# A change to a kernel

A Trainium2 kernel in raw Bass. Each change is traced through the code before it is run; then its result is given, and at the end why.

## The inputs

From the reference program:

~~~python
D_MODEL = 1024
BATCH = 1
SEQ = 1024
DEPTH = 2
MIX_WIDTH = D_MODEL
GROUP_WIDTH = MIX_WIDTH // 4
SSD_HEAD_DIM = 64
SSD_HEADS = GROUP_WIDTH // SSD_HEAD_DIM
SSD_N_GROUPS = 2
SSD_STATE = 128
SSD_CONV = 4
SSD_CHUNK = 128
SSD_XBC = GROUP_WIDTH + 2 * SSD_N_GROUPS * SSD_STATE
RET_HEAD_DIM = 64
RET_HEADS = GROUP_WIDTH // RET_HEAD_DIM
RET_CHUNK = 128
ROPE_BASE = 10000.0
LRU_BLOCKS = 4
LRU_BLOCK_DIM = GROUP_WIDTH // LRU_BLOCKS
LRU_CONV = 4
LRU_C = 8.0
GLA_HEADS = 4
GLA_VAL_DIM = GROUP_WIDTH // GLA_HEADS
GLA_KEY_DIM = GLA_VAL_DIM // 2
GLA_GATE_RANK = 16
GLA_GATE_NORM = 16.0
GLA_CHUNK = 64
D_FF = -(-8 * D_MODEL // (3 * 256)) * 256
DEEPNORM_ALPHA = (2 * DEPTH) ** 0.25
DEEPNORM_BETA = (8 * DEPTH) ** -0.25
EPS = 1e-5
IN_WIDTH = sum(IN_SPLITS)
kernel_name = 'hybrid_ssd_retnet_rglru_gla_deepnorm_adaln'
~~~

The reference program's inputs, by name, type and shape:

~~~text
x: float32 [1, 1024, 1024]
c: float32 [1, 1024]
positions: int32 [1, 1024]
w_ada: float32 [2, 1024, 6144]
b_ada: float32 [2, 6144]
w_in: float32 [2, 1024, 3348]
ssd_conv_w: float32 [2, 4, 768]
ssd_conv_b: float32 [2, 768]
ssd_dt_bias: float32 [2, 4]
ssd_a_log: float32 [2, 4]
ssd_d: float32 [2, 4]
ssd_norm_w: float32 [2, 256]
ret_norm_w: float32 [2, 256]
lru_conv_w: float32 [2, 4, 256]
lru_conv_b: float32 [2, 256]
lru_wa: float32 [2, 4, 64, 64]
lru_ba: float32 [2, 256]
lru_wx: float32 [2, 4, 64, 64]
lru_bx: float32 [2, 256]
lru_lambda: float32 [2, 256]
gla_wg2: float32 [2, 16, 128]
gla_bg: float32 [2, 128]
gla_norm_w: float32 [2, 256]
w_out: float32 [2, 1024, 1024]
ln1_w: float32 [2, 1024]
ln1_b: float32 [2, 1024]
ffn_w_up: float32 [2, 1024, 5632]
ffn_w_down: float32 [2, 2816, 1024]
ln2_w: float32 [2, 1024]
ln2_b: float32 [2, 1024]
~~~

## The kernel

This version passes the check below. Parts that the changes do not touch are left out, as marked.

~~~python
import math
from contextlib import ExitStack
import numpy as np
import concourse.bass as bass
import concourse.mybir as mybir
F32 = mybir.dt.float32
F32R = mybir.dt.float32r
I32 = mybir.dt.int32
ALU = mybir.AluOpType
ACT = mybir.ActivationFunctionType
P = 128
D = 1024
T = 1024
DEPTH = 2
KD = D // P
HALF = 512
GW = 256
CH = 128
NCH = T // CH
# ... lines 20 to 36 left out
ROWS = {}
# ... lines 38 to 81 left out
def mixer_order():
    order = [("params",), ("small", 0), ("small", 1)]
    def tile(t):
        group = [("proj", t, 0), ("proj", t, 1)]
        if t < ADA_PAIRS:
            group = [("ada_sum", t)] + group + [("ada", t)]
        return group
    def spread(units, steps):
        n, out = 0, []
# ... lines 91 to 97 stand in the diff
        order += tile(t)
        if t == 0:
# ... lines 100 to 127 stand in the diff
            "ssd_stats": 1, "ssd_norm": 2, "ret_stats": 1, "ret_norm": 8, "gla_stats": 1, "gla_norm": 4,
            "gla_gate": 2, "lru": 4}
# ... lines 130 to 137 left out
for _step in ORDER:
    MISC[_step] = _n
    _n += 0 if _step[0] in ("proj", "ada") else UNITS_OF.get(_step[0], 0)
# ... lines 141 to 151 left out
    def __init__(self, ctx, nc, name, layer, before=0, step=1):
        self.sem = ctx.enter_context(nc.semaphore(name))
        self.name, self.layer, self.before, self.step = name, layer, before, step
        self.counted = 0
        Signal.all.append(self)
    def inc(self, instruction, times=1):
        self.counted += times
        instruction.then_inc(self.sem, self.step)
    def at(self, l, n):
        return l * (self.layer * self.step) + n * self.step + self.before * self.step
def build(nc, a, out):
    Signal.all = []
    ctx = ExitStack()
    with ctx:
        KB = 1024
# ... lines 167 to 172 left out
        def place(name, shape, dt=F32, at=None):
            if at is None:
                at = region(4 * int(np.prod(shape[1:])))
            return nc.alloc_sbuf_tensor_at(name, shape, dt, offset=at)
# ... lines 177 to 184 left out
        X = region(32 * KB)
        Y = region(48 * KB)
        TMP = region(16 * KB)
        ax = place("ax", [P, KD, T], at=X)
        act_hi = place("act_hi", [P, PART, T], F32R, at=Y)
        act_lo = place("act_lo", [P, PART, T], F32R, at=Y + 24 * KB)
        x_rows = place("x_rows", [P, 8, D], at=Y)
        angle = place("angle", [P, 4, T], at=Y + 32 * KB)
        ga = place("ga", [P, 6, T], at=X)
        gb = place("gb", [P, 6, T], at=X + 24 * KB)
        y = place("y", [P, 8, T], at=Y + 16 * KB)
        cos_sin = place("cos_sin", [P, 2, T], at=Y + 32 * KB)
        small_hi = place("small_hi", [P, KD * 48 + 80], F32R, at=Y + 40 * KB)
        small_lo = place("small_lo", [P, KD * 48 + 80], F32R, at=Y + 42 * KB)
        tmp = place("tmp", [P, 8, HALF], at=TMP)
# ... lines 200 to 205 stand in the diff
        par = place("par", [P, N_ROWS])
        par_rows = place("par_rows", [N_ROWS, P])
# ... lines 208 to 216 left out
        head_par = place("head_par", [P, 14])
        columns = place("columns", [P, 5, 32])
        lru_col = place("lru_col", [P, 6, 2])
        stat = place("stat", [P, 4, 32])
        te = place("te", [P, 8])
        ring = [ctx.enter_context(nc.psum_tensor(f"ring{i}", [P, HALF], F32)) for i in range(4)]
        core = [ctx.enter_context(nc.psum_tensor(f"core{i}", [P, HALF], F32)) for i in range(4)]
        residual = nc.dram_tensor("residual", (KD, P, T), F32, kind="Internal").ap()
        rotary = nc.dram_tensor("rotary", (2, P, T), F32, kind="Internal").ap()
        def signal(name, layer, before=0, step=1):
            return Signal(ctx, nc, name, layer, before, step)
# ... lines 228 to 258 left out
        raw_copied = signal("raw_copied", 36)
        conv_tanh = signal("conv_tanh", 6)
# ... lines 261 to 269 stand in the diff
        norm_wide = signal("norm_wide", 2)
        lru_act = signal("lru_act", 6)
# ... lines 272 to 283 left out
        y_final = signal("y_final", 4)
        par_ready = signal("par_ready", 1)
# ... lines 286 to 295 stand in the diff
        norm_var = signal("norm_var", 3)
        norm_rstd = signal("norm_rstd", 3)
        lru_xr = signal("lru_xr", 2)
# ... lines 299 to 308 left out
        c_ready = signal("c_ready", 0, 1)
# ... lines 310 to 318 stand in the diff
            return const[rows, first:first + n]
        def col(name, i=0):
            first, _ = ROWS[name]
            return par[:, first + i:first + i + 1]
        ident, eps, one = cst("ident"), cst("eps"), cst("one")
        def chunk(c, n=CH):
            return slice(c * n, (c + 1) * n)
        def half_of(h):
            return slice(h * HALF, (h + 1) * HALF)
# ... lines 328 to 330 left out
        def copied_to(t):
            if t < 8:
                return ga[:, t - 2, :]
# ... lines 334 to 338 left out
        def copied_count(t):
            return 2 * copied_tiles.index(t) + 2
# ... lines 341 to 344 left out
        def _(sp):
# ... lines 346 to 361 left out
            with sp.Fori(0, DEPTH) as l:
# ... lines 363 to 369 left out
                def load_ada_pair(pair, layer, col0, times=1):
                    for q in range(2):
                        src = layer_of("w_ada", layer).rearrange("a m n -> (a m) n")[
                            512 * q:512 * q + 512, bass.ds(col0, 256)]
                        sp.wait_ge(ada_raw_free[q].sem, ada_raw_free[q].at(l, pair + (1 - q)))
# ... lines 375 to 435 left out
            sp.wait_ge(out_saved.sem, 16 * NCH)
        @block.gpsimd
        def _(pool):
# ... lines 439 to 443 left out
            with pool.Fori(0, DEPTH) as l:
# ... lines 445 to 450 left out
                def sum_ada(pair, times):
                    raw = ada_raw[0]
                    pool.wait_ge(ada_loaded[0].sem, ada_loaded[0].at(l, pair + 1))
# ... lines 454 to 457 left out
                    pool.wait_ge(ada_sum_used.sem, ada_sum_used.at(l, pair))
# ... lines 459 to 495 left out
        def _(pe):
# ... lines 497 to 526 left out
            with pe.Fori(0, DEPTH) as l:
# ... lines 528 to 541 left out
                for step in ORDER:
# ... lines 543 to 575 left out
                    elif kind == "dt":
                        pe.wait_ge(small_copied.sem, small_copied.at(l, 2))
                        ps = bank_of(step)
                        for c in range(NCH):
# ... lines 580 to 582 left out
                    elif kind == "dt_cum":
                        pe.wait_ge(dt_ready.sem, dt_ready.at(l, 1))
                        ps = bank_of(step)
                        unit_done.inc(pe.matmul(ps[:, 0:32], cst("causal"), columns[:, 1, :], start=True, stop=True))
                    elif kind == "rotate":
                        h = step[2]
# ... lines 589 to 597 stand in the diff
                        for g in range(2):
                            pe.matmul(b_g[:, chunk(g)], ga[:, 2 + g, chunk(n)], ga[:, 4 + g, chunk(n)],
                                      start=True, stop=True)
                        for hd in range(4):
# ... lines 602 to 620 stand in the diff
                        ps = bank_of(step)
                        if g == 0:
                            for c in range(NCH):
                                for j in range(2):
                                    last = pe.matmul(ps[:, c:c + 1], ga[:, 2 + j, chunk(c)], one,
                                                     start=(j == 0), stop=(j == 1))
                        else:
                            raw, sq = (gb[:, 4:6, :], gb[:, 0:2, :]) if g == 1 else (None, ga[:, 0:2, :])
                            for c in range(NCH):
                                for j in range(2):
                                    i = 4 * c + 2 * j
                                    last = pe.matmul(ps[:, i:i + 2], sq[:, j, chunk(c)], cst("head2"),
                                                     start=True, stop=True)
                                    if g == 1:
                                        last = pe.matmul(ps[:, 32 + i:32 + i + 2], raw[:, j, chunk(c)], cst("head2"),
                                                         start=True, stop=True)
                        unit_done.inc(last)
                    elif kind == "ssd_norm":
                        pe.wait_ge(norm_rstd.sem, norm_rstd.at(l, 1))
                        for h in range(2):
                            ps = bank_of(step, h)
                            for c in range(4):
                                last = pe.matmul(ps[:, chunk(c)], stat[:, 0, 4 * h + c:4 * h + c + 1].to_broadcast([P, P]),
                                                 ident, start=True, stop=True)
                            unit_done.inc(last)
                    elif kind in ("ret_norm", "gla_norm"):
                        g = 1 if kind == "ret_norm" else 2
                        pe.wait_ge(norm_wide.sem, norm_wide.at(l, g))
                        u = 0
                        for j in range(2):
                            for h in range(2):
                                for s in ((1, 0) if g == 1 else (0,)):
                                    ps = bank_of(step, u)
                                    for c in range(4):
                                        i = 4 * (4 * h + c) + 2 * j
                                        wide = wide_stat(g, s).rearrange("p j t -> p (j t)")
                                        last = pe.matmul(ps[:, chunk(c)], wide[:, 64 * i:64 * i + P], ident,
# ... lines 658 to 666 stand in the diff
                            transpose(core[2][:, chunk(2 + j)], gb[:, 4 + j, chunk(n)])
                        for j in range(2):
                            for i in range(2):
# ... lines 670 to 682 stand in the diff
                                hd = 2 * j + i
                                pe.matmul(o[64 * i:64 * i + 64], v[:, chunk(hd, 64)],
# ... lines 685 to 701 stand in the diff
                        for i in range(2):
                            last = pe.matmul(core[0][64 * i:64 * i + 64, 0:256],
# ... lines 704 to 730 stand in the diff
                        for h in range(2):
                            for m in range(2):
                                ps = bank_of(step, u)
                                unit_done.inc(pe.matmul(ps[:], lru_w[:, m, n, :], gb[:, 2 + n, half_of(h)],
# ... lines 735 to 806 left out
        def _(act):
            def f(out_, in_, func, **k):
                return act.activation(out_, in_, func, **k)
# ... lines 810 to 820 left out
            with act.Fori(0, DEPTH) as l:
                def wait(signal, n):
                    act.wait_ge(signal.sem, signal.at(l, n))
# ... lines 824 to 852 left out
                for step in ORDER:
# ... lines 854 to 876 left out
                    elif kind == "proj":
# ... lines 878 to 887 left out
                        elif n in gate_slot:
# ... lines 889 to 891 left out
                            gelu_sq.inc(f(tmp2k[4][:], ps[:], ACT.Square))
# ... lines 893 to 895 left out
                        else:
                            free(step, f(copied_to(n)[:, half_of(h)], ps[:], ACT.Copy))
                            raw_copied.inc(act.drain())
                        if h == 1:
                            weight_hi(n + 2, n % 2, n // 2 + 1)
# ... lines 901 to 921 stand in the diff
                                   (ga[:, 2:4, :], ga[:, 0:2, :]))[g]
# ... lines 923 to 927 left out
                        if g:
                            wait(norm_rstd, g + 1)
                            for i in ((0, 1) if g == 1 else (0,)):
# ... lines 931 to 945 stand in the diff
                        act.drain()
                        f(ga[:, 5, :], ga[:, 5, :], ACT.Exp, scale=-1.0)
                        act.drain()
                        gla_gate_act.inc(f(ga[:, 5, :], ga[:, 5, :], ACT.Ln, bias=one))
                        wait(gla_cum, 1)
# ... lines 951 to 966 stand in the diff
                        ba, bx = col("lru_ba", n), lru_col[:, 3, n:n + 1]
# ... lines 968 to 976 left out
                        lru_act.inc(f(e, e, ACT.Exp, scale=lru_col[:, 2, n:n + 1]))
# ... lines 978 to 1040 left out
        def _(dve):
            def tt(out_, a_, b_, op):
                return dve.tensor_tensor(out_, a_, b_, op)
# ... lines 1044 to 1046 left out
            def stt(out_, a_, s, b_, op0, op1):
                return dve.scalar_tensor_tensor(out=out_, in0=a_, scalar=s, in1=b_, op0=op0, op1=op1)
# ... lines 1049 to 1102 left out
            with dve.Fori(0, DEPTH) as l:
                def wait(signal, n):
                    dve.wait_ge(signal.sem, signal.at(l, n))
# ... lines 1106 to 1124 left out
                def convolve(out_, in_, weight, bias):
                    ts(out_, in_, weight(0), bias, ALU.mult, ALU.add)
                    for s in range(1, 4):
                        dve.drain()
                        last = stt(out_[:, s:T], in_[:, 0:T - s], weight(s), out_[:, s:T], ALU.mult, ALU.add)
                    return last
                gate_n = 0
                for step in ORDER:
# ... lines 1133 to 1190 left out
                    elif kind == "proj":
# ... lines 1192 to 1197 left out
                        elif n in gate_slot:
                            i = 2 * (n - 24) + h
                            ps, o, sq = ring[UNIT[step] % 4], y[:, gate_slot[n], half_of(h)], tmp2k[4]
                            wait(gelu_sq, i + 1)
                            ts(sq[:], sq[:], 0.044715, 1.0, ALU.mult, ALU.add)
# ... lines 1203 to 1205 left out
                            free(step, stt(o, o, 1.0, ps[:], ALU.add, ALU.mult))
                    elif kind == "conv":
                        wait(raw_copied, copied_count(n + 2))
                        conv_done.inc(convolve(conv_a[:], ga[:, n, :], lambda s: col("ssd_conv_w", 6 * (3 - s) + n),
                                               col("ssd_conv_b", n)))
                        wait(conv_tanh, n + 1)
                        stt(ga[:, n, :], conv_b[:], 1.0, conv_a[:], ALU.add, ALU.mult)
# ... lines 1213 to 1256 stand in the diff
                        norm_in.inc(dve.drain())
                        ps = products(step)
# ... lines 1259 to 1262 left out
                    elif kind == "ssd_norm":
                        for h in range(2):
                            ps = products(step, h)
                            for j in range(2):
                                o = y[:, j, half_of(h)]
                                last = stt(o, o, col("ssd_norm_w", j), ps[:], ALU.mult, ALU.mult)
                            free(step, last, h)
                        y_final.inc(dve.drain())
                    elif kind == "rotate":
# ... lines 1272 to 1275 left out
                        t_ = tmp2k[5]
                        o = gb[:, n, half_of(h)]
                        free(step, tt(t_[:], cos_sin[:, 1, half_of(h)], ps[:], ALU.mult))
                        tt(o, o, cos_sin[:, 0, half_of(h)], ALU.mult)
                        dve.drain()
                        rotate_lo.inc(tt(o, o, t_[:], ALU.add))
# ... lines 1282 to 1310 stand in the diff
                        dve.drain()
                        tt(stat[:, 2, :], stat[:, 1, :], stat[:, 1, :], ALU.mult)
                        dve.drain()
                        free(step, stt(stat[:, 0, :], ps[:, 0:32], 1 / 64, stat[:, 2, :], ALU.mult, ALU.subtract))
# ... lines 1315 to 1317 left out
                    elif kind == "ret_norm":
                        u = 0
                        for j in range(2):
                            for h in range(2):
                                o = gb[:, 4 + j, half_of(h)]
# ... lines 1323 to 1331 left out
                    elif kind == "gla_gate":
# ... lines 1333 to 1337 left out
                        stt(ga[:, 4, :], ga[:, 4, :], 0.0, ga[:, 5, :], ALU.min, ALU.subtract)
                        dve.drain()
                        dve.memset(ga[:, 5, :], 1.0)
                        dve.drain()
                        dve.memset(ga[:, 5, 0:T:64], 0.0)
                        dve.drain()
                        gla_cum.inc(dve.tensor_tensor_scan(ga[:, 4, :], ga[:, 5, :], ga[:, 4, :], 0.0, ALU.mult, ALU.add))
                        wait(gla_gate_act, 2)
                        wait(raw_copied, copied_count(19))
                        stt(ga[:, 0, :], ga[:, 0, :], 32 ** -0.5, ga[:, 5, :], ALU.mult, ALU.mult)
                        tt(ga[:, 1, :], ga[:, 1, :], ga[:, 4, :], ALU.mult)
                        dve.drain()
                        by = lambda t: t.rearrange("p (c t) -> p c t", t=64)
# ... lines 1351 to 1385 stand in the diff
                        norm_var.inc(dve.drain())
                        wait(norm_dev, 3)
                        norm_rstd.inc(dve.reciprocal(stat[:, 0, :], stat[:, 0, :]))
                    elif kind == "gla_norm":
                        u = 0
                        for j in range(2):
                            for h in range(2):
                                o = ga[:, 2 + j, half_of(h)]
                                ps = products(step, u)
                                free(step, stt(o, o, col("gla_norm_w", j), ps[:], ALU.mult, ALU.mult), u)
                                dve.drain()
# ... lines 1397 to 1406 stand in the diff
                        wait(lru_act, 3 * n + 2)
                        tt(xr, e, e, ALU.mult)
                        dve.drain()
                        lru_in.inc(stt(g, xr, 1.0, g, ALU.add, ALU.mult))
# ... lines 1411 to 1413 left out
                        lru_dve.inc(dve.tensor_tensor_scan(g, e, fi, 0.0, ALU.mult, ALU.add))
                for j in range(2):
                    stt(y[:, 4 + j, :], gb[:, j, :], 0.25, y[:, 4 + j, :], ALU.mult, ALU.mult)
# ... lines 1417 to 1506 left out
        wrong = [(s.name, s.layer, s.counted) for s in Signal.all if s.layer and s.layer != s.counted]
# ... lines 1508 to 1527 left out
~~~

## The check

Each version is built for the chip and then run in the instruction-level simulator with its race detector on. The run must end, and the outputs must be finite and agree with the reference within bounds. A version can fail by a data race, a semaphore race, a deadlock, NaN or inf, wrong values, a read of memory that it has not written, or a refusal by the build. The simulator fills memory that was never written with NaN and refuses most reads of bytes that still belong to an earlier tile. The race detector takes semaphore waits and drains, with what follows from them, as order. Queue order serves between TensorE's matmuls and transposes, except in the row-tile case below; on another engine it does not order a compute instruction's write after an earlier compute instruction's read, whatever the distance. It also counts as data races, when nothing orders them, two engines on one PSUM bank and 32-partition quadrant, reads included; two matmuls from different row tiles of one tiling mode into one bank and quadrant; and two Pool instructions in which different Q7 cores both read or both write the same 16 partitions, the cores being counted from each operand's start partition. A wait on an engine's compute instruction covers its earlier compute instructions. Most reads of SBUF or PSUM bytes last written under another tensor's name are refused, padding included.

## Change 1, to the kernel above

~~~diff
--- before.py
+++ after.py
@@ -91,7 +91,7 @@
         for i, u in enumerate(units):
             out.append(u)
             want = len(steps) * (i + 1) // len(units)
-            out += steps[n:want]
+            out += sum(steps[n:want], [])
             n = want
         return out
     for t in range(8):
@@ -100,28 +100,41 @@
             order += [("dt",), ("dt_cum",)]
         if 2 <= t:
             order.append(("conv", t - 2))
-    ssd = [("ssd_zero",)] + [(s, c) for c in range(NCH) for s in ("ssd_a", "ssd_b")] + [("ssd_stats",), ("ssd_norm",)]
+    def pipelined(name, last_kind=None):
+        groups = [[(name + "_zero",), (name + "_pre", 0), (name + "_mid", 0)]]
+        for c in range(NCH):
+            pre = [(name + "_pre", c + 1)] if c + 1 < NCH else []
+            mid = [(name + "_mid", c + 1)] if c + 1 < NCH else []
+            if last_kind:
+                groups += [[(name + "_b", c)], pre + mid, [(last_kind, c)]]
+            else:
+                groups += [pre, [(name + "_b", c)] + mid]
+        return groups
+    order += tile(8)
     units = []
-    for t in range(8, 16):
+    for t in range(9, 15):
         units += tile(t)
-        if 9 <= t <= 12:
+        if t <= 12:
             units += [("rotate", t - 9, 0), ("rotate", t - 9, 1)]
-    order += units[:4] + spread(units[4:], ssd)
-    ret = [("ret_zero",)] + [(s, c) for c in range(NCH) for s in ("ret_a", "ret_b")] + [("ret_stats",), ("ret_norm",)]
+    order += spread(units, pipelined("ssd"))
+    ret = pipelined("ret")
+    last = tile(15)
+    order += last[:2] + [("ssd_stats",)] + last[2:3] + [("ssd_norm",)] + last[3:] + ret[0]
     units = []
-    for t in range(16, 22):
+    for t in range(16, 21):
         units += tile(t)
-        if t == 19:
+        if t == 20:
             units += [("gla_gate",)]
-    order += spread(units, ret)
-    gla = [("gla_zero",)] + [(s, c) for c in range(NCH) for s in ("gla_a", "gla_b", "gla_c")]
+    order += spread(units, ret[1:])
+    gla = pipelined("gla", "gla_c")
+    last = tile(21)
+    order += last[:2] + [("ret_stats",)] + last[2:3] + [("ret_norm",)] + last[3:] + gla[0]
     units = []
-    for t in range(22, 26):
+    for t in range(22, 25):
         units += tile(t)
-        if t in (23, 24):
-            units += [("lru", t - 23)]
-    order += spread(units, gla)
-    order += [("gla_stats",), ("gla_norm",)]
+        units += {22: [("lru_conv", 0)], 23: [("lru", 0), ("lru_conv", 1)], 24: [("lru", 1)]}[t]
+    order += spread(units, gla[1:])
+    order += [("proj", 25, 0), ("gla_stats",), ("proj", 25, 1), ("gla_norm",)]
     return order
 ORDER = mixer_order()
 UNITS_OF = {"params": 1, "small": 1, "dt": 1, "dt_cum": 1, "proj": 1, "ada": 1, "rotate": 1,
@@ -200,6 +213,11 @@
         small = place("small", [48, T], at=TMP)
         tmp2k = [place(f"tmp2k{i}", [P, HALF], at=TMP + (4 + 2 * i) * KB) for i in range(6)]
         tmp1k = [place(f"tmp1k{i}", [P, 256], at=TMP + (4 + i) * KB) for i in range(12)]
+        gla_m = [tmp2k[1], place("gla_m1", [P, HALF], at=TMP)]
+        gla_v = [tmp1k[5], place("gla_v1", [P, 256], at=TMP + 3 * KB)]
+        gla_k = [tmp1k[4][:, 0:P], tmp1k[4][:, P:2 * P]]
+        gla_h = [tmp1k[6], tmp1k[7], tmp1k[10]]
+        gla_st = [tmp1k[11], place("gla_st1", [P, 256], at=TMP + 2 * KB)]
         conv_a = place("conv_a", [P, T], at=TMP + 4 * KB)
         conv_b = place("conv_b", [P, T], at=TMP + 8 * KB)
         const = place("consts", [P, N_CONST])
@@ -261,9 +279,11 @@
         small_copied = signal("small_copied", 2)
         par_copied = signal("par_copied", 1)
         dt_exp = signal("dt_exp", 1)
-        ssd_act = signal("ssd_act", 2 * NCH)
-        ret_act = signal("ret_act", 2 * NCH)
-        gla_act = signal("gla_act", 2 * NCH)
+        ssd_copied = signal("ssd_copied", NCH)
+        ssd_exp = signal("ssd_exp", NCH)
+        ret_v = signal("ret_v", NCH)
+        gla_kv = signal("gla_kv", NCH)
+        gla_out = signal("gla_out", NCH)
         gla_gate_act = signal("gla_gate_act", 2)
         norm_sq = signal("norm_sq", 3)
         norm_dev = signal("norm_dev", 3)
@@ -286,10 +306,16 @@
         conv_done = signal("conv_done", 6)
         dt_x = signal("dt_x", 1)
         dt_ready = signal("dt_ready", 1)
-        ssd_dve = signal("ssd_dve", 3 * NCH + 1)
+        ssd_exponents = signal("ssd_exponents", NCH)
+        ssd_banks_read = signal("ssd_banks_read", NCH)
+        ssd_operands = signal("ssd_operands", NCH)
+        ssd_state = signal("ssd_state", NCH + 1)
         rotate_lo = signal("rotated", 8)
-        ret_dve = signal("ret_dve", 2 * NCH + 1)
-        gla_dve = signal("gla_dve", 3 * NCH + 1)
+        ret_operands = signal("ret_operands", NCH)
+        ret_state = signal("ret_state", NCH + 1)
+        gla_zeroed = signal("gla_zeroed", 1)
+        gla_masked = signal("gla_masked", NCH)
+        gla_state = signal("gla_state", NCH)
         gla_gate_x = signal("gla_gate_x", 1)
         gla_cum = signal("gla_cum", 1)
         norm_in = signal("norm_in", 1)
@@ -310,9 +336,13 @@
         mod_first = signal("mod_first", 0, 1)
         angle_ready = signal("angle_ready", 0, 1)
         rotary_made = signal("rotary_made", 0, 1)
-        ssd_pe = signal("ssd_pe", 2 * NCH)
-        ret_pe = signal("ret_pe", 2 * NCH)
-        gla_pe = signal("gla_pe", 3 * NCH)
+        ssd_pre_done = signal("ssd_pre_done", NCH)
+        ssd_b_done = signal("ssd_b_done", NCH)
+        ret_pre_done = signal("ret_pre_done", NCH)
+        ret_b_done = signal("ret_b_done", NCH)
+        gla_pre_done = signal("gla_pre_done", NCH)
+        gla_b_done = signal("gla_b_done", NCH)
+        gla_c_done = signal("gla_c_done", NCH)
         out_saved = signal("out_saved", 0, 8, 16)
         def cst(name, rows=slice(None)):
             first, n = CONST[name]
@@ -589,9 +619,12 @@
                         pe.wait_ge(raw_copied.sem, raw_copied.at(l, copied_count(8 + n) - 1 + h))
                         ps = bank_of(step)
                         unit_done.inc(pe.matmul(ps[:], cst("perm"), gb[:, n, half_of(h)], start=True, stop=True))
-                    elif kind == "ssd_a":
-                        pe.wait_ge(ssd_dve.sem, ssd_dve.at(l, 3 * n + 1))
-                        b_cum, b_g, b_t, b_y = core
+                    elif kind == "ssd_pre":
+                        if n == 0:
+                            pe.wait_ge(ssd_state.sem, ssd_state.at(l, 1))
+                        else:
+                            pe.wait_ge(ssd_banks_read.sem, ssd_banks_read.at(l, n))
+                        b_cum, b_g, b_t, _ = core
                         for j in range(2):
                             transpose(b_t[:, chunk(j)], ga[:, j, chunk(n)])
                             transpose(b_t[:, chunk(2 + j)], ga[:, 2 + j, chunk(n)])
@@ -602,19 +635,20 @@
                             i = 4 * n + hd
                             last = pe.matmul(b_cum[:, chunk(hd)], columns[:, 1, i:i + 1].to_broadcast([P, P]),
                                              cst("causal"), start=True, stop=True)
-                        ssd_pe.inc(last)
+                        ssd_pre_done.inc(last)
                     elif kind == "ssd_b":
                         ed, ec, v, v2, bt, hs = tmp2k[0], tmp2k[1], tmp1k[5], tmp1k[6], tmp1k[7], tmp1k[8]
-                        pe.wait_ge(ssd_dve.sem, ssd_dve.at(l, 3 * n + 3))
+                        pe.wait_ge(ssd_operands.sem, ssd_operands.at(l, n + 1))
+                        pe.wait_ge(ssd_state.sem, ssd_state.at(l, n + 1))
                         for hd in range(4):
                             j, i = divmod(hd, 2)
-                            o = core[3][64 * i:64 * i + 64, 256 * (n % 2) + P * j:256 * (n % 2) + P * j + P]
+                            o = core[3][64 * i:64 * i + 64, chunk(j)]
                             pe.matmul(o, v[:, chunk(hd, 64)], ed[:, chunk(hd)], start=True, stop=False)
                             pe.matmul(o, hs[:, chunk(hd, 64)], ec[:, chunk(hd)], start=False, stop=True)
                         for g in range(2):
-                            last = pe.matmul(core[1][:, 256 + P * g:256 + P * g + P], bt[:, chunk(g)],
+                            last = pe.matmul(core[3][:, chunk(2 + g)], bt[:, chunk(g)],
                                              v2[:, chunk(g)], start=True, stop=True)
-                        ssd_pe.inc(last)
+                        ssd_b_done.inc(last)
                     elif kind in ("ssd_stats", "ret_stats", "gla_stats"):
                         g = ("ssd_stats", "ret_stats", "gla_stats").index(kind)
                         pe.wait_ge(norm_sq.sem, norm_sq.at(l, g + 1))
@@ -658,9 +692,11 @@
                                                          start=True, stop=True)
                                     unit_done.inc(last)
                                     u += 1
-                    elif kind == "ret_a":
-                        pe.wait_ge(ret_dve.sem, ret_dve.at(l, 2 * n + 1))
-                        if n == 0:
+                    elif kind == "ret_pre":
+                        if n:
+                            pe.wait_ge(ret_operands.sem, ret_operands.at(l, n))
+                        else:
+                            pe.wait_ge(ret_state.sem, ret_state.at(l, 1))
                             pe.wait_ge(raw_copied.sem, raw_copied.at(l, copied_count(13)))
                         for j in range(2):
                             transpose(core[2][:, chunk(j)], gb[:, 2 + j, chunk(n)])
@@ -670,13 +706,13 @@
                                 r = slice(64 * i, 64 * i + 64)
                                 last = pe.matmul(core[i][:, chunk(j)], gb[r, 2 + j, chunk(n)], gb[r, j, chunk(n)],
                                                  start=True, stop=True)
-                        ret_pe.inc(last)
+                        ret_pre_done.inc(last)
                     elif kind == "ret_b":
                         m, kt, v, qg, hs = tmp2k[0], tmp1k[2], tmp1k[3], tmp1k[4], tmp1k[6]
-                        pe.wait_ge(ret_act.sem, ret_act.at(l, 2 * n + 1))
-                        pe.wait_ge(ret_dve.sem, ret_dve.at(l, 2 * n + 2))
+                        pe.wait_ge(ret_operands.sem, ret_operands.at(l, n + 1))
+                        pe.wait_ge(ret_state.sem, ret_state.at(l, n + 1))
                         for j in range(2):
-                            o = core[3][:, 256 * (n % 2) + P * j:256 * (n % 2) + P * j + P]
+                            o = core[3][:, chunk(j)]
                             pe.matmul(o, hs[:, chunk(j)], qg[:, chunk(j)], start=True, stop=False,
                                       skip_group_check=True)
                             for i in range(2):
@@ -685,17 +721,21 @@
                                           m[:, chunk(hd)], start=False, stop=True,
                                           skip_group_check=True)
                         for j in range(2):
-                            last = pe.matmul(core[1][:, 256 + P * j:256 + P * j + P], kt[:, chunk(j)], v[:, chunk(j)],
+                            last = pe.matmul(core[3][:, chunk(2 + j)], kt[:, chunk(j)], v[:, chunk(j)],
                                              start=True, stop=True)
-                        ret_pe.inc(last)
+                        ret_b_done.inc(last)
                     elif kind == "gla_gate":
                         pe.wait_ge(lru_w_loaded.sem, lru_w_loaded.at(l, 9))
                         for h in range(2):
                             ps = bank_of(step, h)
                             unit_done.inc(pe.matmul(ps[:], gate_w[:], small[0:16, half_of(h)], start=True, stop=True))
-                    elif kind == "gla_a":
+                    elif kind == "gla_pre":
                         qz = tmp2k[0]
-                        pe.wait_ge(gla_dve.sem, gla_dve.at(l, 3 * n + 2))
+                        if n:
+                            pe.wait_ge(gla_masked.sem, gla_masked.at(l, n))
+                            pe.wait_ge(gla_kv.sem, gla_kv.at(l, n))
+                        else:
+                            pe.wait_ge(gla_zeroed.sem, gla_zeroed.at(l, 1))
                         transpose(core[2][:, 0:P], ga[:, 4, chunk(n)])
                         for j in range(2):
                             transpose(core[2][:, chunk(1 + j)], ga[:, 2 + j, chunk(n)])
@@ -704,27 +744,33 @@
                                              ga[:, 1, P * n + 64 * i:P * n + 64 * i + 64],
                                              qz[:].rearrange("p (h t) -> p h t", h=4)[:, :, chunk(i, 64)],
                                              start=True, stop=True)
-                        gla_pe.inc(last)
-                    elif kind in ("gla_b", "gla_c"):
-                        m2, kt, v, hs = tmp2k[1], tmp1k[4], tmp1k[5], tmp1k[6]
-                        i = 0 if kind == "gla_b" else 1
-                        r = slice(64 * i, 64 * i + 64)
-                        outs = (core[3], core[1])
-                        if i == 0:
-                            pe.wait_ge(gla_act.sem, gla_act.at(l, 2 * n + 1))
-                            pe.wait_ge(gla_dve.sem, gla_dve.at(l, 3 * n + 3))
-                            for j in range(2):
-                                for s in range(2):
-                                    hd = 2 * j + s
-                                    pe.matmul(outs[j][64 * s:64 * s + 64, 0:P], v[:, chunk(hd, 64)], m2[:, chunk(hd)],
-                                              start=True, stop=False, skip_group_check=True)
-                        else:
-                            pe.wait_ge(gla_dve.sem, gla_dve.at(l, 3 * n + 4))
+                        gla_pre_done.inc(last)
+                    elif kind == "gla_b":
+                        pe.wait_ge(gla_kv.sem, gla_kv.at(l, n + 1))
+                        if n:
+                            pe.wait_ge(gla_state.sem, gla_state.at(l, n))
+                        for i in range(2):
+                            r = slice(64 * i, 64 * i + 64)
+                            last = pe.matmul(core[1][:, chunk(i, 256)], gla_k[n % 2][r, :], gla_v[n % 2][r, :],
+                                             start=True, stop=True)
+                        gla_b_done.inc(last)
+                    elif kind == "gla_c":
+                        pe.wait_ge(gla_masked.sem, gla_masked.at(l, n + 1))
+                        pe.wait_ge(gla_state.sem, gla_state.at(l, n + 1))
+                        if n:
+                            pe.wait_ge(gla_out.sem, gla_out.at(l, n))
                         for j in range(2):
-                            pe.matmul(outs[j][:, r], hs[:, chunk(j)], ga[:, 0, P * n + 64 * i:P * n + 64 * i + 64],
-                                      start=False, stop=True, skip_group_check=True)
-                        o = core[0][:, 256:512] if i == 0 else core[2][:, 0:256]
-                        gla_pe.inc(pe.matmul(o, kt[r, 0:P], v[r, :], start=True, stop=True))
+                            o = core[3][:, chunk(j)]
+                            for i in range(2):
+                                pe.matmul(o[:, chunk(i, 64)], gla_h[(2 * n + i) % 3][:, chunk(j)],
+                                          ga[:, 0, P * n + 64 * i:P * n + 64 * i + 64],
+                                          start=True, stop=False, skip_group_check=True)
+                            for i in range(2):
+                                hd = 2 * j + i
+                                last = pe.matmul(o[64 * i:64 * i + 64], gla_v[n % 2][:, chunk(hd, 64)],
+                                                 gla_m[n % 2][:, chunk(hd)], start=False, stop=True,
+                                                 skip_group_check=True)
+                        gla_c_done.inc(last)
                     elif kind == "lru":
                         pe.wait_ge(lru_xr.sem, lru_xr.at(l, n + 1))
                         u = 0
@@ -901,21 +947,25 @@
                     elif kind == "conv":
                         wait(conv_done, n + 1)
                         conv_tanh.inc(f(conv_b[:], conv_a[:], ACT.Tanh))
-                    elif kind == "ssd_a":
+                    elif kind == "ssd_mid":
                         ed, ec, bt = tmp2k[0], tmp2k[1], tmp1k[7]
                         if n == 0:
-                            wait(ssd_dve, 1)
-                        wait(ssd_pe, 2 * n + 1)
+                            wait(ssd_state, 1)
+                        else:
+                            wait(ssd_b_done, n)
+                        wait(ssd_pre_done, n + 1)
                         f(bt[:], core[2][:, 256:512], ACT.Copy)
-                        ssd_act.inc(f(ec[:], core[0][:], ACT.Exp))
-                        wait(ssd_dve, 3 * n + 2)
+                        ssd_copied.inc(f(ec[:], core[0][:], ACT.Exp))
+                        wait(ssd_exponents, n + 1)
                         f(ed[:], ed[:], ACT.Exp)
                         f(te[:], te[:], ACT.Exp)
-                        ssd_act.inc(act.drain())
+                        ssd_exp.inc(act.drain())
                     elif kind in ("ssd_stats", "ret_stats", "gla_stats"):
                         g = ("ssd_stats", "ret_stats", "gla_stats").index(kind)
                         if g == 0:
                             wait(norm_in, 1)
+                        elif g == 1:
+                            wait(ret_state, NCH + 1)
                         else:
                             act.drain()
                         raw, sq = ((y[:, 0:2, :], ga[:, 2:4, :]), (gb[:, 4:6, :], gb[:, 0:2, :]),
@@ -931,15 +981,11 @@
                                 last = f(wide_stat(g, i).rearrange("p j (c f) -> p (j c) f", f=64),
                                          stat[:, i, :].unsqueeze(2).to_broadcast([P, 32, 64]), ACT.Copy)
                             norm_wide.inc(last)
-                    elif kind == "ret_a":
-                        wait(ret_pe, 2 * n + 1)
-                        ret_act.inc(f(tmp1k[3][:], core[2][:, 256:512], ACT.Copy))
-                    elif kind == "ret_b":
-                        wait(ret_pe, 2 * n + 2)
-                        for j in range(2):
-                            last = f(gb[:, 4 + j, chunk(n)], core[3][:, 256 * (n % 2) + P * j:256 * (n % 2) + P * j + P],
-                                     ACT.Copy)
-                        ret_act.inc(last)
+                    elif kind == "ret_mid":
+                        if n:
+                            wait(ret_b_done, n)
+                        wait(ret_pre_done, n + 1)
+                        ret_v.inc(f(tmp1k[3][:], core[2][:, 256:512], ACT.Copy))
                     elif kind == "gla_gate":
                         wait(gla_gate_x, 1)
                         f(ga[:, 5, :], ga[:, 4, :], ACT.Abs)
@@ -951,16 +997,16 @@
                         f(ga[:, 5, :], ga[:, 4, :], ACT.Exp, scale=1 / 16)
                         act.drain()
                         gla_gate_act.inc(f(ga[:, 4, :], ga[:, 4, :], ACT.Exp, scale=-1 / 16))
-                    elif kind == "gla_a":
-                        kt, v = tmp1k[4], tmp1k[5]
-                        wait(gla_pe, 3 * n + 1)
-                        f(kt[:, 0:P], core[2][:, 0:P], ACT.Copy)
-                        gla_act.inc(f(v[:], core[2][:, P:3 * P], ACT.Copy))
+                    elif kind == "gla_mid":
+                        if n >= 2:
+                            wait(gla_c_done, n - 1)
+                        wait(gla_pre_done, n + 1)
+                        f(gla_k[n % 2], core[2][:, 0:P], ACT.Copy)
+                        gla_kv.inc(f(gla_v[n % 2][:], core[2][:, P:3 * P], ACT.Copy))
                     elif kind == "gla_c":
-                        wait(gla_pe, 3 * n + 3)
-                        for j in range(2):
-                            last = f(ga[:, 2 + j, chunk(n)], (core[3], core[1])[j][:, 0:P], ACT.Copy)
-                        gla_act.inc(last)
+                        wait(gla_c_done, n + 1)
+                        gla_out.inc(f(ga[:, 2:4, chunk(n)], core[3][:, 0:256].rearrange("p (j t) -> p j t", j=2),
+                                      ACT.Copy))
                     elif kind == "lru":
                         e, g = gb[:, 4, :], gb[:, n, :]
                         fi = gb[:, 5, :]
@@ -1213,44 +1259,44 @@
                         dve.drain()
                     elif kind == "ssd_zero":
                         dve.memset(tmp1k[8][:], 0.0)
-                        ssd_dve.inc(dve.drain())
-                    elif kind == "ssd_a":
+                        ssd_state.inc(dve.drain())
+                    elif kind == "ssd_mid":
                         ed, ec, g, v, v2 = tmp2k[0], tmp2k[1], tmp1k[4], tmp1k[5], tmp1k[6]
-                        wait(ssd_act, 2 * n + 1)
                         by_head = lambda t, m: t.rearrange("p (h m) -> p h m", m=m)
                         cums = by_head(core[0][:], P)
+                        wait(ssd_pre_done, n + 1)
+                        tt(by_head(g[:], P), by_head(core[1][:, 0:256], P),
+                           cst("causal").unsqueeze(1).to_broadcast([P, 2, P]), ALU.mult)
+                        wait(ssd_copied, n + 1)
                         for hd in range(4):
                             ts(ed[:, chunk(hd)], core[0][:, chunk(hd)], columns[:, 2, 4 * n + hd:4 * n + hd + 1], 0.0,
                                ALU.subtract, ALU.min)
                         dve.tensor_copy(te[:, 4:8], cums[:, :, P - 1])
                         tt(te[:, 0:4], cums[:, :, P - 1], columns[:, 2, 4 * n:4 * n + 4], ALU.subtract)
-                        ssd_dve.inc(dve.drain())
-                        tt(by_head(g[:], P), by_head(core[1][:, 0:256], P),
-                           cst("causal").unsqueeze(1).to_broadcast([P, 2, P]), ALU.mult)
+                        ssd_exponents.inc(dve.drain())
                         dt4 = columns[:, 0, 4 * n:4 * n + 4].unsqueeze(2).to_broadcast([P, 4, 64])
                         tt(by_head(v[:], 64), by_head(core[2][:, 0:256], 64), dt4, ALU.mult)
-                        dve.drain()
-                        wait(ssd_act, 2 * n + 2)
-                        pair = lambda t: t.rearrange("p (g i m) -> p g i m", g=2, i=2)
+                        ssd_banks_read.inc(dve.drain())
                         for gr in range(2):
-                            o = ed[:, 256 * gr:256 * gr + 256].rearrange("p (i m) -> p i m", i=2)
+                            o = ec[:, chunk(gr, 256)].rearrange("p (i m) -> p i m", i=2)
+                            tt(o, o, ga[:, 4 + gr, chunk(n)].unsqueeze(1).to_broadcast([P, 2, P]), ALU.mult)
+                        wait(ssd_exp, n + 1)
+                        for gr in range(2):
+                            o = ed[:, chunk(gr, 256)].rearrange("p (i m) -> p i m", i=2)
                             tt(o, o, g[:, chunk(gr)].unsqueeze(1).to_broadcast([P, 2, P]), ALU.mult)
-                            o = ec[:, 256 * gr:256 * gr + 256].rearrange("p (i m) -> p i m", i=2)
-                            tt(o, o, ga[:, 4 + gr, chunk(n)].unsqueeze(1).to_broadcast([P, 2, P]), ALU.mult)
                         tt(by_head(v2[:], 64), by_head(v[:], 64), te[:, 0:4].unsqueeze(2).to_broadcast([P, 4, 64]),
                            ALU.mult)
-                        ssd_dve.inc(dve.drain())
+                        ssd_operands.inc(dve.drain())
                     elif kind == "ssd_b":
                         hs = tmp1k[8][:].rearrange("p (h m) -> p h m", m=64)
-                        wait(ssd_pe, 2 * n + 2)
+                        wait(ssd_b_done, n + 1)
+                        tt(hs, hs, te[:, 4:8].unsqueeze(2).to_broadcast([P, 4, 64]), ALU.mult)
+                        dve.drain()
+                        tt(tmp1k[8][:], tmp1k[8][:], core[3][:, 256:512], ALU.add)
                         for j in range(2):
                             o = ga[:, j, chunk(n)]
-                            stt(o, o, head_par[:, 12 + j:13 + j],
-                                core[3][:, 256 * (n % 2) + P * j:256 * (n % 2) + P * j + P], ALU.mult, ALU.add)
-                        tt(hs, hs, te[:, 4:8].unsqueeze(2).to_broadcast([P, 4, 64]), ALU.mult)
-                        dve.drain()
-                        tt(tmp1k[8][:], tmp1k[8][:], core[1][:, 256:512], ALU.add)
-                        ssd_dve.inc(dve.drain())
+                            stt(o, o, head_par[:, 12 + j:13 + j], core[3][:, chunk(j)], ALU.mult, ALU.add)
+                        ssd_state.inc(dve.drain())
                     elif kind == "ssd_stats":
                         for j in range(2):
                             tt(y[:, j, :], y[:, j, :], ga[:, j, :], ALU.mult)
@@ -1282,29 +1328,31 @@
                         dve.drain()
                     elif kind == "ret_zero":
                         dve.memset(tmp1k[6][:], 0.0)
-                        ret_dve.inc(dve.drain())
-                    elif kind == "ret_a":
+                        ret_state.inc(dve.drain())
+                    elif kind == "ret_mid":
                         m, kt, qg = tmp2k[0], tmp1k[2], tmp1k[4]
-                        wait(ret_act, 2 * n + 1)
                         by = lambda t, w: t.rearrange("p (h m) -> p h m", m=w)
+                        tt(by(qg[:], P), gb[:, 0:2, chunk(n)], by(cst("ret_in"), P), ALU.mult)
+                        wait(ret_pre_done, n + 1)
                         for i in range(2):
                             tt(by(m[:], P)[:, i::2, :], by(core[i][:, 0:256], P), by(cst("ret_decay"), P)[:, i::2, :],
                                ALU.mult)
+                        wait(ret_v, n + 1)
                         tt(by(kt[:], 64), by(core[2][:, 0:256], 64), cst("ret_end").unsqueeze(2).to_broadcast([P, 4, 64]),
                            ALU.mult)
-                        tt(by(qg[:], P), gb[:, 0:2, chunk(n)], by(cst("ret_in"), P), ALU.mult)
-                        ret_dve.inc(dve.drain())
+                        ret_operands.inc(dve.drain())
                     elif kind == "ret_b":
                         st, hs = tmp1k[5], tmp1k[6]
-                        wait(ret_pe, 2 * n + 2)
+                        wait(ret_b_done, n + 1)
                         by = lambda t, w: t.rearrange("p (h m) -> p h m", m=w)
-                        tt(by(st[:], P), by(core[1][:, 256:512], P), cst("block2").unsqueeze(1).to_broadcast([P, 2, P]),
+                        tt(by(st[:], P), by(core[3][:, 256:512], P), cst("block2").unsqueeze(1).to_broadcast([P, 2, P]),
                            ALU.mult)
+                        dve.tensor_copy(gb[:, 4:6, chunk(n)], by(core[3][:, 0:256], P))
                         dve.drain()
                         for j in range(2):
                             stt(hs[:, chunk(j)], hs[:, chunk(j)], cst("ret_chunk")[:, j:j + 1], st[:, chunk(j)],
                                 ALU.mult, ALU.add)
-                        ret_dve.inc(dve.drain())
+                        ret_state.inc(dve.drain())
                     elif kind == "ret_stats":
                         ps = products(step)
                         free_last = ts(stat[:, 1, :], ps[:, 32:64], 1 / 64, None, ALU.mult)
@@ -1351,35 +1399,34 @@
                         tt(by(ga[:, 4, :]), by(ga[:, 1, :]),
                            by(ga[:, 5, :])[:, :, 63:64].to_broadcast([P, T // 64, 64]), ALU.mult)
                         dve.drain()
-                    elif kind == "gla_zero":
-                        dve.memset(tmp1k[6][:], 0.0)
-                        dve.memset(tmp2k[1][:], 0.0)
-                        gla_dve.inc(dve.drain())
-                    elif kind == "gla_a":
-                        qz, m2 = tmp2k[0], tmp2k[1]
+                    elif kind in ("gla_zero", "gla_mid"):
                         by = lambda t: t.rearrange("p (h t) -> p h t", h=4)
-                        tt(by(qz[:]), ga[:, 0, chunk(n)].unsqueeze(1).to_broadcast([P, 4, P]),
-                           cst("head4").unsqueeze(2).to_broadcast([P, 4, P]), ALU.mult)
-                        gla_dve.inc(dve.drain())
-                        wait(gla_pe, 3 * n + 1)
+                        if kind == "gla_zero":
+                            for t in (gla_h[0], *gla_m):
+                                dve.memset(t[:], 0.0)
+                        else:
+                            if n >= 2:
+                                wait(gla_c_done, n - 1)
+                            wait(gla_pre_done, n + 1)
+                            for i in range(2):
+                                r = slice(64 * i, 64 * i + 64)
+                                tt(by(gla_m[n % 2][r, :])[:, :, chunk(i, 64)], by(core[0][r, 0:256]),
+                                   cst("causal64", r).unsqueeze(1).to_broadcast([64, 4, 64]), ALU.mult)
+                        c = 0 if kind == "gla_zero" else n + 1
+                        if c < NCH:
+                            tt(by(tmp2k[0][:]), ga[:, 0, chunk(c)].unsqueeze(1).to_broadcast([P, 4, P]),
+                               cst("head4").unsqueeze(2).to_broadcast([P, 4, P]), ALU.mult)
+                        (gla_zeroed if kind == "gla_zero" else gla_masked).inc(dve.drain())
+                    elif kind == "gla_b":
+                        wait(gla_b_done, n + 1)
                         for i in range(2):
-                            r = slice(64 * i, 64 * i + 64)
-                            tt(by(m2[r, :])[:, :, chunk(i, 64)], by(core[0][r, 0:256]),
-                               cst("causal64", r).unsqueeze(1).to_broadcast([64, 4, 64]), ALU.mult)
-                        gla_dve.inc(dve.drain())
-                    elif kind in ("gla_b", "gla_c"):
-                        st, hs = tmp1k[7], tmp1k[6]
-                        i = 0 if kind == "gla_b" else 1
-                        wait(gla_pe, 3 * n + 2 + i)
-                        states = core[0][:, 256:512] if i == 0 else core[2][:, 0:256]
-                        tt(st[:], states, cst("block4"), ALU.mult)
-                        dve.drain()
-                        end = P * n + 64 * i + 63
-                        stt(hs[:], hs[:], ga[:, 5, end:end + 1], st[:], ALU.mult, ALU.add)
-                        if i == 0:
-                            gla_dve.inc(dve.drain())
-                        else:
+                            tt(gla_st[i][:], core[1][:, chunk(i, 256)], cst("block4"), ALU.mult)
+                        for i in range(2):
                             dve.drain()
+                            end = P * n + 64 * i + 63
+                            stt(gla_h[(2 * n + i + 1) % 3][:], gla_h[(2 * n + i) % 3][:], ga[:, 5, end:end + 1],
+                                gla_st[i][:], ALU.mult, ALU.add)
+                        gla_state.inc(dve.drain())
                     elif kind == "gla_stats":
                         ps = products(step)
                         free(step, ts(stat[:, 0, :], ps[:, 0:32], 1 / 64, None, ALU.mult))
@@ -1397,10 +1444,12 @@
                                 tt(y[:, 6 + j, half_of(h)], y[:, 6 + j, half_of(h)], o, ALU.mult)
                                 u += 1
                         y_final.inc(dve.drain())
+                    elif kind == "lru_conv":
+                        wait(raw_copied, copied_count(22 + n))
+                        lru_xr.inc(convolve(gb[:, 2 + n, :], gb[:, n, :], lambda s: col("lru_conv_w", 2 * (3 - s) + n),
+                                            col("lru_conv_b", n)))
                     elif kind == "lru":
                         xr, e, fi, g = gb[:, 2 + n, :], gb[:, 4, :], gb[:, 5, :], gb[:, n, :]
-                        wait(raw_copied, copied_count(22 + n))
-                        lru_xr.inc(convolve(xr, g, lambda s: col("lru_conv_w", 2 * (3 - s) + n), col("lru_conv_b", n)))
                         wait(lru_act, 3 * n + 1)
                         stt(fi, fi, 1.0, xr, ALU.add, ALU.mult)
                         dve.drain()
~~~

### Trace

**Step 1. Hunks in order.**
- `mixer_order`: `spread` now takes lists (`sum(steps[n:want], [])`). New `pipelined` emits zero, pre, mid, b (and c). SSD, ret and gla are re-interleaved with tiles, and `lru_conv` is split from `lru`.
- Placement: `gla_m1` at TMP+0 to 2 KB, `gla_st1` at TMP+2, `gla_v1` at TMP+3, all over `small`. `gla_h` is `tmp1k[6], [7], [10]`.
- Signals: `ssd_act/dve/pe`, `ret_*` and `gla_*` are replaced by one signal per event.
- PE: `ssd_pre/b` and `ret_pre/b` put both output and state in `core[3]`. `gla_b` puts both states in `core[1]`, and `gla_c` puts outputs in `core[3]`.
- ACT: `ssd_mid`, `ret_mid`, `gla_mid`, and `gla_c` as one copy. `ret_stats` waits for `ret_state`.
- DVE: matching mid and b steps, two state columns in `gla_st`, `lru_conv`.

**Step 2. Does the SSD pipeline order its banks?**
PE order is pre0, pre1, b0, pre2, b1, and so on. For n=1, `ssd_pre` waits `ssd_banks_read.at(l, 1)`, incremented by a DVE drain after `core[0]`, `core[1]` and `core[2]` are read. That DVE code first passed `wait(ssd_copied, n + 1)`, so the ACT reads of `core[2]` and `core[0]` are covered too. Before that wait DVE reads only `core[1]`, a bank ACT does not touch. `ssd_b` waits `ssd_operands` n+1 and `ssd_state` n+1; the latter is one zero plus n finished DVE b steps, so the `core[3]` readers of n-1 are done. The last trip, n=7, waits 8 of 9. The total of 9 matches `NCH + 1`.

On the SBUF side, ACT mid n writes `bt` and `ec` after `wait(ssd_b_done, n)`. DVE mid n follows its own b n-1, which waited the same count. `te` is reread in DVE b n before mid n+1 rewrites it, with a drain between. The in-place `ec` multiply is after `ssd_copied`, and the `ed` multiply after `ssd_exp`. SSD closes.

**Step 3. Does retention hold?**
DVE `ret_mid` n=1 writes `qg` before any wait of its own. Does PE b0 still read it? The group is `[(name + "_b", c)] + mid`, so DVE has already passed `wait(ret_b_done, 1)` in b0. `ret_pre` 1 waits `ret_operands` 1, which follows `wait(ret_v, 1)`, so both readers of `core[2]` are covered.

The row-sliced score matmuls `gb[r, ...]` go to `core[i]`: row tile 0 to bank `core[0]`, row tile 64 to bank `core[1]`. They are separate banks. In `ret_b` every contraction is over 128 partitions, so sharing `core[3]` involves no different row tiles. Each later `start=True` clears bits only after the preceding column group has ended, which is harmless by the Trainium skill's PSUM page: bits are cleared, data stays. `ret_stats` on ACT gets `wait(ret_state, NCH + 1)` because DVE now writes `gb[:, 4:6]`. Retention closes.

**Step 4. Are the new TMP names safe?**
`gla_m1`, `gla_v1` and `gla_st1` lie over `small`, which the PE `gla_gate` matmul reads at t=20. The first overwrite is the DVE memset in `gla_zero`, after DVE consumed the gate products. ACT's write of `gla_v1` comes at n=1, after `gla_pre_done` 2. First writes come before first reads: both `gla_m` are zeroed, `gla_v` is filled over 128 partitions, and `gla_h[1]`, `gla_h[2]` and `gla_st` are written by `gla_b` before use. The gelu scratch `tmp2k[4]` is TMP+12 to 14 KB, while `tmp1k[10]` is at TMP+14 KB: disjoint.

**Step 5. Can `gla_pre` 0 read an unfinished v tile?**
It waits only `gla_zeroed` 1. Chunk 0 needs only half 0 of the v tiles, whose ACT copy precedes `norm_wide`. `gla_zeroed` follows DVE `ret_norm`, which follows PE work that waited `norm_wide`. For n=1 the wait `gla_kv` 1 comes from ACT after the half-1 copies of the v tiles. Closed.

**Step 6. Is the `gla_h` ring of three deep enough?**
DVE b1 writes `gla_h[0]` then `gla_h[1]`, and PE c0 reads `gla_h[0]` and `gla_h[1]`. DVE b1 waits `gla_b_done` 2, and PE order is b0, pre1, c0, b1, so that wait covers c0. At n=4, indices 0 and 1 are written; c3 read 0 and 1, and precedes b4 on PE. At n=7 the same reasoning applies. `gla_st` is DVE-only. `gla_m[n % 2]` and `gla_v[n % 2]` are rewritten from n=2 after `gla_c_done` n-1, the use two steps back. No wait refers to a later step of its own chain, so no cycle shows.

**Step 7. What do the two matmuls of `gla_b` write?**
The lines are:
`r = slice(64 * i, 64 * i + 64)`
`last = pe.matmul(core[1][:, chunk(i, 256)], gla_k[n % 2][r, :], gla_v[n % 2][r, :],`

For i=0 the operands sit on partitions 0 to 63: contraction 64, row tile 0, 128 output columns. It writes `core[1][:, 0:256]` on all four quadrants. For i=1 the operands sit on partitions 64 to 127: row tile 64, same tiling mode. It writes `core[1][:, 256:512]` on all four quadrants. A `[P, HALF]` fp32 tensor is 2 KiB per partition, so the two halves are one bank.

Is anything between them? The waits on `gla_kv` and `gla_state` stand before the loop, and the loop body is one matmul with no wait or drain. PE queue order does not serve across row tiles of one tiling mode that write one bank and quadrant. The Trainium skill's PSUM page says different row tiles may not access one bank at the same time, that software must synchronize them, and that measured cases raise a collision or give wrong sums.

In the code before, the two states went to `core[0][:, 256:512]` for i=0 and `core[2][:, 0:256]` for i=1, with `pe.wait_ge(gla_dve.sem, gla_dve.at(l, 3 * n + 4))` before the second. Both the separate banks and the wait are gone. Disjoint columns do not help, since the rule counts bank and quadrant. It happens at n=0 in layer 0 and at every later chunk.

**Step 8. Remaining places.**
`gla_c` contracts over 128 partitions throughout, so its shared `core[3]` is not split by row tile, and `gla_out` n guards reuse. `lru_conv` n precedes `lru` n in the order, and `lru_xr` still counts two. Whether hidden PE and ACT chains skip kinds such as `ssd_mid` is in left-out lines; the printed branches have the pairs they need. New ACT and DVE operands read PSUM, or SBUF at partition starts 0 and 64, in the ordinary way.

**Step 9. Weighing.**
SSD and retention come earlier and close. No build refusal or deadlock shows in printed lines. The row-tile conflict in `gla_b` is certain on every schedule, because both matmuls stand back to back on PE. The forecast is that the race detector reports a PSUM bank conflict in `core[1]` at the first `gla_b`.

Verdict before the run: it fails with a data race (chance of passing: 5 in 100).

### Result

The version failed with a data race.

~~~text
PsumBankConflict: PSUM bank conflict (core 0): PE WRITE(core1) and the earlier PE WRITE(core1) both use PSUM bank 5, partitions 0-31, and nothing orders them: the earlier instruction is PE instruction #1789 and engine PE is only synchronized with PE instructions through #1788. PSUM collision: two Tensor Engine matmuls from different row tiles (stationary operands at SBUF partitions 0 and 64, tiling mode 64x128) write the same PSUM bank quadrant (partitions 0-127 and 0-127) without ordering. The PE array runs different row tiles of one tiling mode concurrently; on trn2 this is NRT error 1004 (PSUM_COLLISION) at 4 or more fp32 columns per matmul and silently wrong sums at 1-2 columns.
Prior Instruction I-4662 :  PE Matmult wait:S[gla_kv]>=R[PE_tmp_4659] out=[dt.float32@core1_set:[[512, 128], [1, 256]]] in=[dt.float32@tmp1k5_86_set:[[256, 64], [1, 256]], dt.float32@tmp1k4_85_set:[[256, 64], [1, 128]]] start_tensor_calc=True stop_tensor_calc=True tile_size=(64, 128) tile_position=(0, 0) 
Current Instruction I-4663 :  PE Matmult out=[dt.float32@core1_set+256:[[512, 128], [1, 256]]] in=[dt.float32@tmp1k5_86_set+16384:[[256, 64], [1, 256]], dt.float32@tmp1k4_85_set+16384:[[256, 64], [1, 128]]] start_tensor_calc=True stop_tensor_calc=True tile_size=(64, 128) tile_position=(64, 0)  update:S[gla_b_done]++1
~~~

## Trying a fix

Step 7 found it: I-4662 and I-4663 are the `gla_b` matmuls, row tiles 0 and 64 in `core1`, bank 5. The second state moves to `core[3]`, behind `gla_out`. In `gla_c`, the second `start=True` clears the first's written-bits; score matmuls now open each group.

~~~diff
--- before.py
+++ after.py
@@ -750,7 +750,8 @@
                         if n:
                             pe.wait_ge(gla_state.sem, gla_state.at(l, n))
+                            pe.wait_ge(gla_out.sem, gla_out.at(l, n))
                         for i in range(2):
                             r = slice(64 * i, 64 * i + 64)
-                            last = pe.matmul(core[1][:, chunk(i, 256)], gla_k[n % 2][r, :], gla_v[n % 2][r, :],
+                            last = pe.matmul((core[1], core[3])[i][:, chunk(i, 256)], gla_k[n % 2][r, :], gla_v[n % 2][r, :],
                                              start=True, stop=True)
                         gla_b_done.inc(last)
@@ -763,12 +764,12 @@
                             o = core[3][:, chunk(j)]
                             for i in range(2):
-                                pe.matmul(o[:, chunk(i, 64)], gla_h[(2 * n + i) % 3][:, chunk(j)],
-                                          ga[:, 0, P * n + 64 * i:P * n + 64 * i + 64],
-                                          start=True, stop=False, skip_group_check=True)
+                                hd = 2 * j + i
+                                pe.matmul(o[64 * i:64 * i + 64], gla_v[n % 2][:, chunk(hd, 64)],
+                                          gla_m[n % 2][:, chunk(hd)], start=True, stop=False,
+                                          skip_group_check=True)
                             for i in range(2):
-                                hd = 2 * j + i
-                                last = pe.matmul(o[64 * i:64 * i + 64], gla_v[n % 2][:, chunk(hd, 64)],
-                                                 gla_m[n % 2][:, chunk(hd)], start=False, stop=True,
-                                                 skip_group_check=True)
+                                last = pe.matmul(o[:, chunk(i, 64)], gla_h[(2 * n + i) % 3][:, chunk(j)],
+                                                 ga[:, 0, P * n + 64 * i:P * n + 64 * i + 64],
+                                                 start=False, stop=True, skip_group_check=True)
                         gla_c_done.inc(last)
                     elif kind == "lru":
@@ -1421,5 +1422,5 @@
                         wait(gla_b_done, n + 1)
                         for i in range(2):
-                            tt(gla_st[i][:], core[1][:, chunk(i, 256)], cst("block4"), ALU.mult)
+                            tt(gla_st[i][:], (core[1], core[3])[i][:, chunk(i, 256)], cst("block4"), ALU.mult)
                         for i in range(2):
                             dve.drain()
~~~

The two row tiles now write separate banks. In `core[3]`, `gla_out` n puts ACT's read before `gla_b` n, and `gla_state` n + 1 puts the DVE read before `gla_c` n. No signal count changes, and the new wait needs only `gla_c` n - 1, earlier in PE order, so no cycle arises. The reordered sums keep both terms. What remains is a fault in left-out lines or later `lru` work that the first stop hid. Chance of passing: 84 in 100.

The patched version passed the check.

The run confirms that the patched version passes in the simulator; it was not run on a chip. The patch cures the row-tile fault. It gives up the overlap of `gla_b` n with ACT's copy of chunk n - 1, and leaves the `gla_out` wait in `gla_c` redundant. The `gla_c` hunk was not tested alone. "needs only `gla_c` n - 1" is false: `gla_out` n also follows ACT's `gla_mid` n, whose `gla_pre` n is earlier on PE.

## Why change 1 failed

The deciding rule is on the Trainium skill's PSUM page: row tiles of one mode may run at once, and software must order their writes to a bank and quadrant. Before the change, separate banks and a `gla_dve` wait protected the two states. A chip would be harmed: the page gives error 1004 at four or more columns, and here there are 256.

The second fault falls under the same page's rule on written-bits, and was read from the code, since no run showed it. A matmul with `start=True` clears the bits, not the data, of its whole bank on the quadrants it writes. A later one with `start=False` overwrites where the bit is clear. In the failing version, which stopped before `gla_c`, the second `gla_h` matmul would clear the bits of columns 0 to 63 of `o`, so the `gla_m` matmuls would replace the `gla_h` term there.

The trace in hindsight. The forecast before the run was right, and step 7 decided it. Step 8 omitted a later fault: its remarks on `gla_c` cover row tiles and bank reuse, but not the second `start=True`. That fault was not run on its own; by the PSUM page it gives wrong values. In the patched version the score matmuls open each group and the `gla_h` matmuls add to it, which removes that fault too. Step 8 left open what the left-out branches do. The passing run, which keeps the new SSD and retention schedules, supports steps 2 and 3 in the simulator.

To carry over. When two matmuls write one PSUM bank with no wait between them, compare their row tiles and the quadrants they write, since disjoint columns do not separate different row tiles.
